# A change to a kernel

A Trainium2 kernel in raw Bass. Each change is traced through the code before it is run; then its result is given, and at the end why.

## The inputs

From the reference program:

~~~python
D_MODEL = 1024
BATCH = 1
SEQ = 512
DEPTH = 2
DEC_BATCH = 8
DEC_SEQ = 1
PAST_LEN = 2048
PAGE_SIZE = 128
N_AB_LAYERS = (DEPTH + 1) // 2
N_C_LAYERS = DEPTH // 2
FOX_HEADS = 4
FOX_DIM = 128
FOX_W = FOX_HEADS * FOX_DIM
Q_BLOCK = 128
GDN_HEADS = 4
GDN_DK = 128
GDN_DV = 128
GDN_QK_W = GDN_HEADS * GDN_DK
GDN_V_W = GDN_HEADS * GDN_DV
GDN_CONV_DIM = 2 * GDN_QK_W + GDN_V_W
CONV_W = 4
GDN_CHUNK = 64
AB_SPLITS = (FOX_W, 2 * FOX_W, 3 * FOX_W, 3 * FOX_W + FOX_HEADS,
             3 * FOX_W + FOX_HEADS + GDN_CONV_DIM,
             3 * FOX_W + FOX_HEADS + GDN_CONV_DIM + GDN_V_W,
             3 * FOX_W + FOX_HEADS + GDN_CONV_DIM + GDN_V_W + GDN_HEADS)
AB_IN = 3 * FOX_W + FOX_HEADS + GDN_CONV_DIM + GDN_V_W + 2 * GDN_HEADS
AB_MIX_W = FOX_W + GDN_V_W
RET_HEADS = 8
RET_DK = 128
RET_DV = 256
RET_QK_W = RET_HEADS * RET_DK
RET_V_W = RET_HEADS * RET_DV
RET_CHUNK = 128
C_IN = 2 * RET_QK_W + 2 * RET_V_W
ROPE_BASE = 10000.0
D_FF = 2816
EPS = 1e-6
~~~

The reference program's inputs, by name, type and shape:

~~~text
x_prompt: float32 [1, 512, 1024]
x_sample: float32 [8, 1, 1024]
cache_fox_k: float32 [1, 160, 128, 4, 128]
cache_fox_v: float32 [1, 160, 128, 4, 128]
cache_fox_logf: float32 [1, 160, 128, 4]
page_table: int32 [8, 16]
state_gdn_conv: float32 [1, 8, 3, 1536]
state_gdn_S: float32 [1, 8, 4, 128, 128]
state_ret_S: float32 [1, 8, 8, 128, 256]
norm_g: float32 [2, 3, 1024]
final_norm_g: float32 [1024]
ffn_w_gu: float32 [2, 2, 1024, 5632]
ffn_w_down: float32 [2, 2, 2816, 1024]
ab_w_in: float32 [1, 1024, 3596]
ab_w_out: float32 [1, 1024, 1024]
fox_b_f: float32 [1, 4]
gdn_conv_w: float32 [1, 4, 1536]
gdn_A_log: float32 [1, 4]
gdn_dt_bias: float32 [1, 4]
gdn_norm_g: float32 [1, 128]
c_w_in: float32 [1, 1024, 6144]
c_w_out: float32 [1, 2048, 1024]
ret_norm_g: float32 [1, 2048]
~~~

## The kernel

This version passes the check below. Parts that the changes do not touch are left out, as marked.

~~~python
from contextlib import ExitStack
import numpy as np
import concourse.bass as bass
from concourse import mybir
F32 = mybir.dt.float32
F32R = mybir.dt.float32r
I32 = mybir.dt.int32
ALU = mybir.AluOpType
ACT = mybir.ActivationFunctionType
AX = mybir.AxisListType.X
P = 128
D_MODEL, D_FF = 1024, 2816
SEQ, DEC = 512, 8
TOK = SEQ + DEC
HALF = TOK // 2
KD = D_MODEL // P
KF = D_FF // P
KH = KF // 2
NBLK = SEQ // P
FOX_HEADS = GDN_HEADS = 4
RET_HEADS, RET_DV = 8, 256
N_PAGES, N_POOL = 16, 160
CONV_W, CONV_CH = 4, 12
AB_CH = 28
EPS = 1e-6
LEVELS = 7
# ... lines 27 to 30 left out
CONST_AT = {}
# ... lines 32 to 34 left out
PAR_NORM, PAR_FINAL, PAR_CONV, PAR_GDN, PAR_RET, PAR_ROWS = 0, 48, 56, 104, 105, 121
ROW_LOGF, ROW_GC, ROW_BETA, ROW_NEGC = 0, 32, 64, 96
# ... lines 37 to 41 left out
        at, n = CONST_AT[name]
# ... lines 43 to 68 left out
class Steps:
    def __init__(self, sem, names):
        self.sem, self.names, self.next = sem, names, 0
        self.opened = 0
    def done(self, instruction, name):
        assert self.names[self.next % len(self.names)] == name, (name, self.names[self.next % len(self.names)])
        self.next += 1
        instruction.then_inc(self.sem, 1)
    def value(self, name, turn=0):
        return turn * len(self.names) + (self.names.index(name) + 1) + self.opened
    def turns(self, n):
        return len(self.names) * n + self.opened
def hold(engine, sem, value, least=1):
    if not isinstance(value, int):
        engine.wait_ge(sem, least)
    engine.wait_ge(sem, value)
def await_turns(engine, steps, n):
    hold(engine, steps.sem, steps.turns(n))
def await_step(engine, steps, name, turn=0):
    hold(engine, steps.sem, steps.value(name, turn))
def trunk_program(nc, x_prompt, x_sample, cache_k, cache_v, cache_logf, page_table, state_conv, state_gdn, state_ret,
# ... lines 90 to 95 left out
    cursor = {"main": 0}
    def at(name, shape, offset, dt=F32):
        size = 4 * int(np.prod(shape[1:]))
        assert offset % 32 == 0 and offset + size <= room, (name, offset, size, room)
        return nc.alloc_sbuf_tensor_at(name, shape, dt, offset=base + offset)
    def new(name, shape, dt=F32, area="main"):
        offset = cursor[area]
        cursor[area] = offset + -(-4 * int(np.prod(shape[1:])) // 32) * 32
        return at(name, shape, offset, dt)
    with ctx:
        def sem(name):
            return ctx.enter_context(nc.semaphore(name))
        X = new("X", [P, KD, TOK])
        IDENT = new("IDENT", [P, P])
        ONES = new("ONES", [P, P])
# ... lines 111 to 113 left out
        PAR = new("PAR", [P, P])
        RSTD = new("RSTD", [P, TOK])
        SSQ = new("SSQ", [P, TOK])
# ... lines 117 to 122 stand in the diff
        TH = new("TH", [P, TOK])
        ring_at = cursor["main"]
# ... lines 125 to 142 left out
        ACC = [ctx.enter_context(nc.psum_tensor(f"ACC{i}", [P, 2, 512], F32)) for i in range(4)]
        def bank(b, n=512):
            return ACC[b // 2][:, b % 2, 0:n]
        def halves(a):
            return a.rearrange("p (n t) -> p n t", n=2)
        consts_in = sem("consts_in")
# ... lines 149 to 154 stand in the diff
        split = sem("split")
        used = sem("used")
        tile_free = sem("tile_free")
# ... lines 158 to 160 left out
        xl_ready = sem("xl_ready")
# ... lines 162 to 168 left out
        stored = sem("stored")
        stores = [0]
        unit_at, tile_at = {}, {}
# ... lines 172 to 190 left out
        AB_Q, AB_K, AB_V, AB_CONV, AB_Z = 0, 4, 8, 12, 24
        PRJ = new("PRJ", [P, AB_CH, TOK], area="proj")
        MOH = new("MOH", [P, KD, TOK], F32R, "proj")
        MOL = new("MOL", [P, KD, TOK], F32R, "proj")
        LEV = new("LEV", [P, LEVELS, P], area="ab")
        R = new("R", [P, TOK], area="ab")
# ... lines 197 to 214 left out
        STAT = new("STAT", [P, NBLK, 4], area="fp")
        SCORE_BANK = (0, 1, 7, 5)
        KTOKS = new("KTOKS", [DEC, FOX_HEADS * P], area="fp")
        VTOKS, QTOK = RSTD[0:DEC, 0:FOX_HEADS * P], TH[0:DEC, 0:FOX_HEADS * P]
# ... lines 219 to 253 left out
        v_pe = Steps(sem("v_pe"), [f"{s}{w}" for s in range(2) for w in ("raw", "folded")])
# ... lines 255 to 263 left out
        fs_dve = Steps(sem("fs_dve"), ["suf15"] + [f"suf{g}" for g in range(14, -1, -1)]
                       + ["addlater", "qk", "scale", "addcn", "sn", "mx", "mxc", "dg", "m", "sub", "subn", "dn", "den", "rinv",
                          "norm", "normn", "vn", "add", "lo"])
        AB_UNIT, AB_TILE = unit_at["ab_in"], tile_at["ab_in"]
        AB_FREE = AB_TILE + AB_CH + 1 + 4
        SCALE = float(P) ** -0.5
        GQ, GK, GV = AB_CONV, AB_CONV + 4, AB_CONV + 8
# ... lines 271 to 277 left out
        cursor["gs"] = cursor["abwork"]
        KQ = new("KQ", [P, NJ, 2], area="gs")
        KC, QKP, EGS, VN2, W1, W2 = (new(n, [P, GDN_HEADS, DEC], area="gs") for n in ("KC", "QKP", "EGS", "VN2", "W1", "W2"))
# ... lines 281 to 286 stand in the diff
        convrows_in = sem("convrows_in")
        ss_in = sem("ss_in")
        gp_pe = Steps(sem("gp_pe"), ["prev", "tails"])
# ... lines 290 to 298 stand in the diff
        gl_act = Steps(sem("gl_act"), ["kts", "vts", "gam", "eg", "kdc", "egc"] + [f"t{n}" for n in range(1, LEVELS)]
                       + ["u", "wt", "o"])
        gl_dve = Steps(sem("gl_dve"), ["xi", "xit", "dt", "gd", "gamm", "kbt", "qet", "at", "attn", "bege", "vb", "kbe", "kd"]
                       + ["ats0", "xt0", "ats1", "x0"] + [w for n in range(1, LEVELS) for w in ([f"ats{n + 1}", f"x{n}", f"xt{n}"] if n < LEVELS - 1 else [f"xt{n}"])]
                       + ["vn", "s"])
        state_clear = sem("state_clear")
# ... lines 305 to 314 stand in the diff
        RMOH = new("RMOH", [P, RCH, TOK], F32R, "ret")
        RGATE = at("RGATE", [P, RCH, TOK], cursor["ret"])
        RMOL = new("RMOL", [P, RCH, TOK], F32R, "ret")
# ... lines 318 to 342 left out
        rm_act = Steps(sem("rm_act"), ["vt0", "vt1", "o0", "o1", "tk", "sq0", "sq1", "std", "si0", "hi0", "si1", "hi1"])
        rm_dve = Steps(sem("rm_dve"), ["kd", "att", "qd", "qsd", "qkp", "vsc", "s0", "s1", "s2", "s3", "ov", "os", "c0", "c1",
# ... lines 345 to 347 left out
        rss_stored = sem("rss_stored")
        rsp_stored = sem("rsp_stored")
# ... lines 350 to 352 left out
        def ret_turns(engine, turn):
            turn(0, 0)
            with engine.Fori(0, RET_HEADS // 2 - 1) as i:
                turn(2 * i + 1, 1)
# ... lines 357 to 363 stand in the diff
        v_pool.opened, v_pe.opened = len(v_pool.names), len(v_pe.names)
        def load_keys(engine, store, slot, first, n):
            hold(engine, prod_done, n + 1)
            for g in range(KBATCH):
                page = engine.value_load(PT_SB[0:1, bass.ds(first + g, 1)], min_val=0, max_val=N_POOL - 1)
                engine.dma_start(KPAGES[store][:, slot, g, :], cache_k[0, bass.ds(page, 1)].rearrange("a t h d -> (a t) (h d)"))\
                      .then_inc(kpage_in[slot], 16)
        block = ctx.enter_context(nc.Block())
        @block.sync
        def _(sp):
            def store(to, of):
                stores[0] += 1
                sp.dma_start(to, of).then_inc(stored, 16)
            for s in (fk_stored, fv_stored, rss_stored, rsp_stored):
                sp.sem_inc(s, 16)
            def load_unit(unit, slot, nk, source):
                hold(sp, split, unit + 1)
                sp.dma_start(RAW[:, slot, 0:nk, :], source).then_inc(raw_in[slot], 16)
# ... lines 382 to 425 left out
            slot = (AB_UNIT + AB_CH) % 2
            hold(sp, split, AB_UNIT + AB_CH + 1)
            for at_col, c0, dst_sem in ((ROW_LOGF, 3 * 512, raw_in[slot]), (ROW_GC, 3588, small_in), (ROW_BETA, 3592, small_in)):
                sp.dma_start(RAW[:, slot, 0:KD, at_col:at_col + 4], abw[:, :, c0:c0 + 4]).then_inc(dst_sem, 16)
            sp.wait_ge(gate_dve.sem, gate_dve.value("rt"))
            store(fl_prompt[0, 0].rearrange("(n p) h -> p n h", p=P), RT[:, :, ROW_LOGF:ROW_LOGF + 4])
# ... lines 432 to 439 stand in the diff
            sp.dma_start(conv_sample[0][:, CONV_W - 2, :], TAILS[CONV_W - 1:, :]).then_inc(tails_stored, 16)
            sp.wait_ge(used, AB_UNIT + AB_CH + 3)
            with sp.Fori(0, FOX_HEADS) as h:
# ... lines 443 to 448 left out
                sp.dma_start(fv_prompt[0, 0].rearrange("(n p) h d -> p n h d", p=P)[:, :, bass.ds(h, 1), :]
# ... lines 450 to 456 stand in the diff
                sp.dma_start(SS[:, h * DEC:(h + 1) * DEC, :], state_gdn[0][:, h].rearrange("b k v -> k b v")).then_inc(ss_in, 16)
            with sp.Fori(0, NBLK) as c:
                for s in range(2):
                    last, turn = 1 - s, c if s == 1 else c - 1
                    for m, steps, name in ((2, v_pool, "add2"), (3, v_pe, "raw"), (s, v_pool, "add"), (last, v_pe, "folded")):
                        await_step(sp, steps, f"{last}{name}", turn)
                        for g in range(4 * m, 4 * m + 4):
# ... lines 464 to 482 stand in the diff
            load_down(2)
# ... lines 484 to 489 left out
            sp.dma_start(DECS[:, :, :], consts[:, c0:c0 + 3 * RET_HEADS].rearrange("p (a c) -> p a c", a=3)).then_inc(ret_consts_in, 16)
            cw = c_in[0].rearrange("(k p) c -> p k c", p=P)
            V0, G0 = 2 * RET_HEADS * P, 2 * RET_HEADS * P + RET_HEADS * RET_DV
            def load_turn(h, parity):
                first = ret_first(h)
# ... lines 495 to 499 left out
                if not (isinstance(h, int) and h == 0):
                    for col in ((h - 1) * RET_DV + G0, (h - 1) * RET_DV + G0 + P):
# ... lines 502 to 515 stand in the diff
            sp.wait_ge(final_copied.sem, final_copied.value("sample"))
            store(y_sample.rearrange("b o d -> (b o) d"), YTOKS[:, :])
            sp.wait_ge(stored, 16 * stores[0])
        @block.gpsimd
        def _(pool):
            def split_unit(unit, slot, nk, raw_count):
# ... lines 522 to 526 left out
                pool.tensor_tensor(WLO[:, slot, 0:nk, :], RAW[:, slot, 0:nk, :], WHI[:, slot, 0:nk, :].bitcast(F32),
                                   ALU.subtract).then_inc(split, 1)
# ... lines 529 to 542 left out
            pool.wait_ge(fs_dve.sem, fs_dve.value("norm"))
# ... lines 544 to 566 left out
            def split_turn(h, parity):
                first = ret_first(h)
# ... lines 569 to 573 left out
            split_phase("ret_out", KD, KD // 2, 4)
            split_phase("up3", KD, KF // 2, 4)
# ... lines 576 to 586 stand in the diff
                        for n in range(2):
                            ins = pe.matmul(ACC[acc][:, n, 0:HALF], w[:, slot, k, :],
                                            a[:, k0 + k, n * HALF:(n + 1) * HALF],
                                            start=first and opens, stop=final and closes)
                ins.then_inc(used, 1)
            def statistics(r):
                pe.wait_ge(ssq_ready, SSQ_STEPS * (r + 1))
                for n in range(2):
                    ins = pe.matmul(ACC[3][:, n, 0:HALF], ONES[:, :], SSQ[:, n * HALF:(n + 1) * HALF], start=True, stop=True)
# ... lines 596 to 608 stand in the diff
                        hold(pe, tile_free, t0 + 2 * i + s + 3)
# ... lines 610 to 616 stand in the diff
            pe.wait_ge(inputs_in, 7 * 16)
            pe.transpose(bank(7, PAR_ROWS), PROWS[0:PAR_ROWS, :], IDENT[0:PAR_ROWS, 0:PAR_ROWS]).then_inc(par_turned, 1)
            for d in range(KD):
                if d >= 4:
                    pe.wait_ge(tile_free, d + 1)
                elif d == 3:
                    pe.wait_ge(par_ready, 1)
                for n in range(NBLK):
# ... lines 625 to 634 stand in the diff
            def broadcast_q(b):
                hold(pe, selb_ready, b + 1)
# ... lines 637 to 642 stand in the diff
            ins.then_inc(qtok_turned, 1)
# ... lines 644 to 651 left out
            pe.wait_ge(tile_free, AB_TILE + AB_CH + 3)
            project(AB_UNIT + AB_CH, (AB_UNIT + AB_CH) % 2, KD, 0, XH, XL)
            pe.wait_ge(tile_free, AB_FREE)
# ... lines 655 to 670 left out
            for c in range(CONV_CH):
                rows = DEC * (CONV_W - 1)
# ... lines 673 to 711 left out
            pe.wait_ge(fp_dve.sem, fp_dve.value("lo", FOX_HEADS - 1))
            for h in range(FOX_HEADS):
                pe.matmul(bank(4)[:, h * DEC:(h + 1) * DEC], IDENT[:, ROW_LOGF + h:ROW_LOGF + h + 1].broadcast_to([P, P]), R[:, SEQ:TOK], start=True, stop=True)
            pe.wait_ge(fs_dve.sem, fs_dve.value("qk"))
            fs_pe.done(pe.matmul(bank(4)[:, NDH:2 * NDH], ONES[:, :], QKS[:, :, :].rearrange("p b h -> p (b h)"), start=True, stop=True), "snew")
            pe.wait_ge(fs_dve.sem, fs_dve.value("mx"))
            fs_pe.done(pe.transpose(bank(5)[0:NDH, 0:P], MX[:, :, :].rearrange("p b h -> p (b h)"), IDENT[:, :]), "turn")
            pe.wait_ge(fs_dve.sem, fs_dve.value("dg"))
            fs_pe.done(pe.matmul(bank(6, NDH), ONES[0:NDH, :], DG[:, :], start=True, stop=True), "max")
# ... lines 721 to 732 stand in the diff
                return ins
            with pe.Fori(0, NBLK) as c:
# ... lines 735 to 791 left out
            pe.wait_ge(gl_act.sem, gl_act.value("o", NBLK - 1))
            pe.wait_ge(ss_in, 16 * GDN_HEADS)
            pe.wait_ge(gs_dve.sem, gs_dve.value("qkp"))
# ... lines 795 to 802 left out
            gs_pe.done(pe.transpose(bank(2)[0:NJ, 0:P], KC[:, :, :].rearrange("p h b -> p (h b)"), IDENT[:, :]), "kt")
            pe.wait_ge(gs_dve.sem, gs_dve.value("a3"))
            gs_pe.done(pe.transpose(bank(3)[0:NJ, 0:P], VN2[:, :, :].rearrange("p h b -> p (h b)"), IDENT[:, :]), "vt")
# ... lines 806 to 833 stand in the diff
                g, o = h - 1, 1 - p
                count = [0]
# ... lines 836 to 844 left out
                def update(n):
                    if n >= 2:
                        await_step(pe, rm_dve, f"u{n - 2}", g)
                    for b in range(2):
                        ins = pe.matmul(bank(6 + n % 2)[:, b * RET_DV:(b + 1) * RET_DV], KBLK[:, (2 * n + b) % (DEC // 2), :],
                                        KVT[:, P:3 * P], start=True, stop=True)
# ... lines 851 to 856 stand in the diff
                    hold(pe, states_stepped, g + 1)
# ... lines 858 to 866 left out
                if not is_first:
                    await_step(pe, rm_dve, "att", g)
# ... lines 869 to 893 left out
                if not is_first:
# ... lines 895 to 906 left out
                    await_step(pe, rm_act, "sq1", g)
# ... lines 908 to 912 left out
                    await_step(pe, rm_dve, "kb0", g)
# ... lines 914 to 916 left out
                    await_step(pe, rm_dve, "kb1", g)
# ... lines 918 to 926 stand in the diff
            for n in range(NBLK):
# ... lines 928 to 937 left out
        def _(act):
            def norm_chunk(r, d):
# ... lines 940 to 943 left out
                act.activation(XH[:, bass.ds(d, 1), :].rearrange("p a t -> p (a t)"),
                               X[:, bass.ds(d, 1), :].rearrange("p a t -> p (a t)"), ACT.Identity,
                               scale=PAR[:, bass.ds(PAR_NORM + KD * r + d, 1)]).then_inc(xh_ready, 1)
# ... lines 947 to 957 left out
            def deviation(r):
                act.wait_ge(stat_done, r + 1)
                act.activation(halves(RSTD[:, :]), ACC[3][:, :, 0:HALF], ACT.Sqrt, bias=EPSC[:, 0:1],
                               scale=1.0 / D_MODEL).then_inc(std_ready, 1)
            def up(f, logf_count=0):
                t0 = tile_at[f"up{f}"]
# ... lines 964 to 1021 left out
            with act.Fori(0, FOX_HEADS) as h:
                def chunk(first):
                    return PRJ[:, bass.ds(h + first, 1), 0:SEQ].rearrange("p a t -> p (a t)")
                def exponent(q):
                    await_step(act, fp_dve, f"neg{q}", h)
                    fp_act.done(act.activation(PROB[:, q, 0:(q + 1) * P], bank(SCORE_BANK[q], (q + 1) * P), ACT.Exp,
                                               bias=STAT[:, q, 1:2], accum_out=STAT[:, q, 2:3]), f"exp{q}")
# ... lines 1029 to 1044 left out
                fp_act.done(act.activation(MOH[:, bass.ds(h, 1), 0:SEQ].rearrange("p a t -> p (a t)"), bank(4), ACT.Copy), "hi")
            act.wait_ge(fk_stored, 16 * FOX_HEADS + 16)
# ... lines 1047 to 1072 stand in the diff
                await_turns(act, gl_dve, c)
                gl_act.done(act.activation(KTS[:, :, :], chunk_of(GK), ACT.Copy), "kts")
                gl_act.done(act.activation(VTS[:, :, :], chunk_of(GV), ACT.Copy), "vts")
                await_step(act, gl_dve, "gd", c)
# ... lines 1077 to 1089 left out
                await_step(act, v_pe, "1folded", c)
                act.activation(OS[:, :, bass.ds(2 * c, 2)], bank(7, 2 * FOX_HEADS).rearrange("p (s h) -> p h s", s=2), ACT.Copy).then_inc(vo_copied, 1)
            act.wait_ge(fs_dve.sem, fs_dve.value("add"))
# ... lines 1093 to 1095 left out
            gs_act.done(act.activation(BEQ[:, :, :].rearrange("p n j -> p (n j)"), bank(1, 3 * NJ), ACT.Copy), "beq")
            act.wait_ge(gs_pe.sem, gs_pe.value("kt"))
            gs_act.done(act.activation(KTK[:, :], bank(2)[0:NJ, 0:P], ACT.Copy), "kt")
# ... lines 1099 to 1111 stand in the diff
            up(1)
            norm_chunks(3)
# ... lines 1114 to 1118 left out
            def ret_turn(h, p):
                first, is_first, is_last = ret_first(h), isinstance(h, int) and h == 0, isinstance(h, int) and h == RET_HEADS
# ... lines 1121 to 1125 left out
                def gate(v):
# ... lines 1127 to 1140 left out
                if not is_first:
# ... lines 1142 to 1155 left out
                    rm_act.done(act.activation(halves(TB[:, :]), ACC[2][:, :, 0:HALF], ACT.Sqrt, bias=EPSC[:, 0:1],
                                               scale=1.0 / RET_DV), "std")
# ... lines 1158 to 1173 left out
        def _(dve):
# ... lines 1175 to 1200 left out
            def reciprocal(r):
                dve.wait_ge(std_ready, r + 1)
                dve.reciprocal(RSTD[:, :], RSTD[:, :]).then_inc(rstd_ready, 1)
                dve.wait_ge(rstd_ready, r + 1)
            def up(f):
                t0, u0 = tile_at[f"up{f}"], unit_at[f"up{f}"]
                with dve.Fori(0, KF // 2) as i:
                    for s in range(2):
# ... lines 1209 to 1214 left out
                        dve.tensor_tensor(halves(TB[:, :]), ACC[2 * s + 1][:, :, 0:HALF], halves(RSTD[:, :]),
                                          ALU.mult).then_inc(tile_free, 1)
                        hold(dve, act_ready, n + 1)
                        hold(dve, tile_free, t + 6)
                        dve.tensor_tensor(TH[:, :], TA[:, :], TB[:, :], ALU.mult).then_inc(hfull_ready, 1)
                        hold(dve, hh_ready, n + 1)
                        dve.tensor_tensor(HL[:, bass.ds(2 * i + s, 1), :].rearrange("p a t -> p (a t)"), TH[:, :],
                                          HH[:, bass.ds(2 * i + s, 1), :].rearrange("p a t -> p (a t)").bitcast(F32),
                                          ALU.subtract).then_inc(h_ready, 1)
            dve.sem_inc(tile_free, 4)
            dve.sem_inc(states_stepped, 1)
            for steps in OPENED["dve"]:
                dve.sem_inc(steps.sem, 1)
            dve.memset(ONES[:, :], 1.0).then_inc(ones_set, 1)
# ... lines 1229 to 1234 stand in the diff
            dve.wait_ge(cols_clear, 3)
            dve.memset(COLS[ROW_GC:ROW_GC + 4, 2:3], -1.0).then_inc(cols_clear, 1)
# ... lines 1237 to 1241 left out
            for d in range(KD + 1):
# ... lines 1243 to 1247 left out
                dve.tensor_copy(X[:, d, 0:SEQ], ACC[d % 4][:, 0, 0:SEQ]).then_inc(x_part, 1)
# ... lines 1249 to 1397 left out
            chain(dve.tensor_tensor(DEN[:, :, :], bank(7, NDH).rearrange("p (b h) -> p b h", h=FOX_HEADS), SN[:, :, :], ALU.add), "den")
            chain(dve.reciprocal(DEN[:, :, :], DEN[:, :, :]), "rinv")
# ... lines 1400 to 1415 stand in the diff
            with dve.Fori(0, NBLK) as c:
# ... lines 1417 to 1441 left out
                gl_dve.done(dve.tensor_tensor(AT[:, :, :], heads_of(4), GAM[:, :, :], ALU.mult), "at")
# ... lines 1443 to 1483 left out
            chain(dve.tensor_tensor(OS[:, :, :], OS[:, :, :], OT[:, :, :], ALU.add), "add")
            dve.wait_ge(fs_act.sem, fs_act.value("hi"))
# ... lines 1486 to 1493 left out
            def chain_g(ins, name):
                gs_dve.done(ins, name)
                dve.wait_ge(gs_dve.sem, gs_dve.value(name))
# ... lines 1497 to 1506 left out
            chain_g(dve.tensor_tensor(W1[:, :, :], read[:, :, :, 1], EGS[:, :, :], ALU.mult), "o1")
# ... lines 1508 to 1536 stand in the diff
            up(1)
# ... lines 1538 to 1543 left out
            def ret_turn(h, p):
                first, is_first, is_last = ret_first(h), isinstance(h, int) and h == 0, isinstance(h, int) and h == RET_HEADS
                g, o = h - 1, 1 - p
                K_SCALE = float(P) ** -0.5
                def scaled(n, out):
                    hold(dve, used, RU + first + n + 3)
                    dve.tensor_tensor(halves(out), ACC[n % 2][:, :, 0:HALF], halves(RSTD[:, :]), ALU.mult).then_inc(tile_free, 1)
# ... lines 1551 to 1578 left out
                def gate(v):
# ... lines 1580 to 1607 left out
                            rm_dve.done(dve.tensor_copy(SALL[0][:, :], kv), "s0")
# ... lines 1609 to 1681 left out
~~~

## The check

Each version is built for the chip and then run in the instruction-level simulator with its race detector on. The run must end, and the outputs must be finite and agree with the reference within bounds. A version can fail by a data race, a semaphore race, a deadlock, NaN or inf, wrong values, a read of memory that it has not written, or a refusal by the build. The simulator fills memory that was never written with NaN and refuses most reads of bytes that still belong to an earlier tile. The race detector takes semaphore waits and drains, with what follows from them, as order. Queue order serves between TensorE's matmuls and transposes, except in the row-tile case below; on another engine it does not order a compute instruction's write after an earlier compute instruction's read, whatever the distance. It also counts as data races, when nothing orders them, two engines on one PSUM bank and 32-partition quadrant, reads included; two matmuls from different row tiles of one tiling mode into one bank and quadrant; and two Pool instructions in which different Q7 cores both read or both write the same 16 partitions, the cores being counted from each operand's start partition. A wait on an engine's compute instruction covers its earlier compute instructions. Most reads of SBUF or PSUM bytes last written under another tensor's name are refused, padding included.

## Change 1, to the kernel above

~~~diff
--- before.py
+++ after.py
@@ -117,6 +117,7 @@
         SQ = new("SQ", [P, TOK])
         EPSC = new("EPSC", [P, 4])
         ZERO = new("ZERO", [P, 1, 1])
+        ROWSEL = new("ROWSEL", [P, 104])
         COLS = new("COLS", [P, 4])
         TA = new("TA", [P, TOK])
         TB = new("TB", [P, TOK])
@@ -149,6 +150,7 @@
         inputs_in = sem("inputs_in")
         cols_clear = sem("cols_clear")
         ones_set = sem("ones_set")
+        rowsel_set = sem("rowsel_set")
         raw_in = [sem("raw_in0"), sem("raw_in1")]
         zero_set = sem("zero_set")
         hi_split = sem("hi_split")
@@ -281,6 +283,12 @@
         BEQ = new("BEQ", [P, 3, NJ], area="gs")
         KTK, VTK = (new(n, [NJ, P], area="gs") for n in ("KTK", "VTK"))
         VBD = new("VBD", [NJ, 2, DEC, P], area="gs")
+        ROWSEL_ONE, NORM_ROWS = 35, 64
+        SQH = at("SQH", [P, 2 * GDN_HEADS, TOK], cursor["abwork"])
+        SQO, NRM = (at(n, [P, GDN_HEADS, TOK], cursor["abwork"] + a) for n, a in (("SQO", 12 * 1024), ("NRM", 12 * 1024 + 4 * GDN_HEADS * TOK)))
+        assert cursor["gs"] <= cursor["abwork"] + 12 * 1024
+        def row_select(r):
+            return ROWSEL[:, ROWSEL_ONE - r:ROWSEL_ONE - r + NORM_ROWS]
         KDC, EGC, BEGE = (new(n, [P, GDN_HEADS], area="ab") for n in ("KDC", "EGC", "BEGE"))
         tails_stored = sem("tails_stored")
         gdn_stored = sem("gdn_stored")
@@ -290,9 +298,9 @@
         gp_act = Steps(sem("gp_act"), ["prev", "tail0", "tail1", "tail2"])
         cv_dve = Steps(sem("cv_dve"), ["z", "p3", "s0", "p2", "s1", "p1", "s2", "w3"])
         cv_act = sem("cv_act")
-        ln_act = Steps(sem("ln_act"), ["sq0", "sq1", "std0", "std1"])
-        ln_pe = Steps(sem("ln_pe"), ["sum0", "sum1"])
-        ln_dve = Steps(sem("ln_dve"), ["inv0", "mul0", "inv1", "mul1"])
+        ln_act = Steps(sem("ln_act"), ["sqq", "sqk", "stdq", "stdk"])
+        ln_pe = Steps(sem("ln_pe"), ["sum"] + [f"b{j}" for j in range(2 * GDN_HEADS)])
+        ln_dve = Steps(sem("ln_dve"), ["inv"] + [f"mul{j}" for j in range(2 * GDN_HEADS)])
         gl_pe = Steps(sem("gl_pe"), ["gcb", "bb", "ktok", "vtok", "a", "qk"]
                       + ["t0"] + [f"{w}{n}" for n in range(1, LEVELS) for w in (("t", "x", "xt") if n < LEVELS - 1 else ("t", "xt"))]
                       + ["u", "wt", "ws", "o", "s"])
@@ -305,10 +313,10 @@
         gs_pe = Steps(sem("gs_pe"), ["r", "bc", "kt", "vt"] + [f"up{h}" for h in range(GDN_HEADS)])
         gs_act = Steps(sem("gs_act"), ["egs", "beq", "kt", "vt"])
         gs_dve = Steps(sem("gs_dve"), ["kq0", "kq1", "kc", "qkp", "a1", "a2", "a3", "o1", "o2", "o3"]
-                       + [f"{w}{h}" for h in range(GDN_HEADS) for w in ("bd", "s")])
+                       + ["bd0", "bd1", "s0", "bd2", "s1", "bd3", "s2", "s3"])
         go_act = Steps(sem("go_act"), ["sq", "std", "hi"])
-        go_pe = Steps(sem("go_pe"), ["sum"])
-        go_dve = Steps(sem("go_dve"), ["inv", "norm", "gate", "lo"])
+        go_pe = Steps(sem("go_pe"), ["sum"] + [f"b{j}" for j in range(GDN_HEADS)])
+        go_dve = Steps(sem("go_dve"), ["inv"] + [f"norm{j}" for j in range(GDN_HEADS)] + ["gate", "lo"])
         FOX_PROBS = fs_dve.value("vn")
         FOX_END = fs_dve.value("lo")
         RCH = 2 * RET_HEADS
@@ -357,7 +365,7 @@
                 turn(2 * i + 2, 0)
             turn(RET_HEADS - 1, 1)
             turn(RET_HEADS, 0)
-        OPENED = {"act": (gl_act,), "dve": (gl_dve, ln_dve, go_dve)}
+        OPENED = {"act": (gl_act,), "dve": (gl_dve,)}
         for group in OPENED.values():
             for steps in group:
                 steps.opened = 1
@@ -432,8 +440,8 @@
             sp.wait_ge(gate_dve.sem, gate_dve.value("rts"))
             store(fl_sample.rearrange("a b o h -> (a b o) h"), RTS[:, ROW_LOGF:ROW_LOGF + 4])
             sp.wait_ge(fs_act.sem, fs_act.value("vtok"))
-            store(fk_sample[0].rearrange("b o h d -> (b o) (h d)"), KTOKS[:, :])
-            store(fv_sample[0].rearrange("b o h d -> (b o) (h d)"), VTOKS)
+            sp.dma_start(fk_sample[0].rearrange("b o h d -> (b o) (h d)"), KTOKS[:, :]).then_inc(tails_stored, 16)
+            sp.dma_start(fv_sample[0].rearrange("b o h d -> (b o) (h d)"), VTOKS).then_inc(tails_stored, 16)
             store(conv_sample[0][:, 0:CONV_W - 2, :], state_conv[0][:, 1:CONV_W - 1, :])
             sp.wait_ge(gp_act.sem, gp_act.value("tail2"))
             sp.dma_start(conv_prompt[0, 0], TAILS[0:CONV_W - 1, :]).then_inc(tails_stored, 16)
@@ -450,7 +458,7 @@
                              .rearrange("p n a d -> p n (a d)"), VT).then_inc(fv_stored, 16)
             sp.wait_ge(fk_stored, 16 * FOX_HEADS + 16)
             sp.wait_ge(fv_stored, 16 * FOX_HEADS + 16)
-            sp.wait_ge(tails_stored, 32)
+            sp.wait_ge(tails_stored, 64)
             sp.wait_ge(sum_done, DEC * N_PAGES // KBATCH + 1)
             sp.wait_ge(fs_dve.sem, FOX_PROBS)
             for h in range(GDN_HEADS):
@@ -464,19 +472,22 @@
                             page = sp.value_load(PT_SB[0:1, bass.ds(2 * N_PAGES * c + (N_PAGES * s + g), 1)], min_val=0, max_val=N_POOL - 1)
                             sp.dma_start(VPAGES[:, g, :], cache_v[0, bass.ds(page, 1)].rearrange("a t h d -> (a t) (h d)"))\
                               .then_inc(vpage_in[m], 16)
+            abo = ab_out[0].rearrange("(k p) c -> p k c", p=P)
+            def load_out(i):
+                for s in range(2):
+                    load_unit(unit_at["ab_out"] + 2 * i + s, (unit_at["ab_out"] + s) % 2, KD,
+                              abo[:, :, bass.ds(2 * P * i + P * s, P)])
+            sp.wait_ge(v_pe.sem, v_pe.value("1folded", NBLK - 1))
+            load_out(0)
             sp.wait_ge(gl_dve.sem, gl_dve.value("s", NBLK - 1))
             store(gs_prompt[0, 0].rearrange("h k v -> k h v"), STATE[:, :, :])
             for h in range(GDN_HEADS):
                 sp.wait_ge(gs_dve.sem, gs_dve.value(f"s{h}"))
                 store(gs_sample[0][:, h].rearrange("b k v -> k b v"), SS[:, h * DEC:(h + 1) * DEC, :])
-            gdn_stores = stores[0]
-            sp.wait_ge(stored, 16 * gdn_stores)
+            sp.wait_ge(stored, 16 * stores[0])
             sp.sem_inc(gdn_stored, 1)
-            abo = ab_out[0].rearrange("(k p) c -> p k c", p=P)
-            with sp.Fori(0, KD // 2) as i:
-                for s in range(2):
-                    load_unit(unit_at["ab_out"] + 2 * i + s, (unit_at["ab_out"] + s) % 2, KD,
-                              abo[:, :, bass.ds(2 * P * i + P * s, P)])
+            with sp.Fori(1, KD // 2) as i:
+                load_out(i)
             load_up(1)
             load_down(1)
             load_up(2)
@@ -502,14 +513,14 @@
                         load_unit(RU + first + n, (RU + n) % 2, KD, cw[:, :, bass.ds(col, P)])
                         n += 1
             ret_turns(sp, load_turn)
-            sp.wait_ge(rsp_stored, 16 * RET_HEADS + 16)
-            sp.wait_ge(rss_stored, 16 * RET_HEADS + 16)
             co = c_out[0].rearrange("(s k p) c -> p s k c", p=P, k=KD)
             with sp.Fori(0, KD // 2) as i:
                 for s in range(4):
                     load_unit(unit_at["ret_out"] + 4 * i + s, (unit_at["ret_out"] + s) % 2, KD,
                               co[:, s % 2, :, bass.ds(2 * P * i + P * (s // 2), P)])
             load_up(3)
+            sp.wait_ge(rsp_stored, 16 * RET_HEADS + 16)
+            sp.wait_ge(rss_stored, 16 * RET_HEADS + 16)
             load_down(3)
             sp.wait_ge(final_copied.sem, final_copied.value("tok3"))
             store(y_prompt[0].rearrange("(n p) d -> p n d", p=P), YTOK[:, :, :])
@@ -576,11 +587,13 @@
             split_phase("down3", KH, KD // 2, 4)
         @block.tensor
         def _(pe):
-            def project(unit, slot, nk, acc, hi, lo, k0=0, last=True, ready=None):
+            def project(unit, slot, nk, acc, hi, lo, k0=0, last=True, ready=None, late=None):
                 hold(pe, split, unit + 3)
                 for k in range(nk):
                     if ready is not None:
                         pe.wait_ge(ready[0], ready[1] + k0 + k)
+                    if late is not None and k0 + k == late[0]:
+                        pe.wait_ge(late[1], late[2])
                     first = k == 0 and k0 == 0
                     final = last and k == nk - 1
                     for w, a, opens, closes in ((WHI, hi, True, False), (WHI, lo, False, False), (WLO, hi, False, True)):
@@ -596,13 +609,18 @@
                 ins.then_inc(stat_done, 1)
             def up(f):
                 u0, t0, r = unit_at[f"up{f}"], tile_at[f"up{f}"], NORM_OF[f"up{f}"]
-                with pe.Fori(0, KF // 2) as i:
+                def two_pairs(i, first=False):
                     for s in range(4):
-                        hold(pe, tile_free, t0 + 4 * i + s + 1)
-                        if s == 2:
+                        hold(pe, tile_free, t0 + s + 3 if first and s < 2 else t0 + 4 * i + s + 1)
+                        if first and s == 3:
                             pe.wait_ge(std_ready, r + 1)
                         project(u0 + 4 * i + s, (u0 + s) % 2, KD, s, XH, XL, ready=(xl_ready, KD * r + 1))
-            def down(name, hi, lo, nk, per_chunk, ready):
+                        if first and s == 0:
+                            statistics(r)
+                two_pairs(0, first=True)
+                with pe.Fori(1, KF // 2) as i:
+                    two_pairs(i)
+            def down(name, hi, lo, nk, per_chunk, ready, late=None):
                 u0, t0 = unit_at[name], tile_at[name]
                 with pe.Fori(0, KD // 2) as i:
                     for s in range(2):
@@ -610,7 +628,7 @@
                         for m in range(per_chunk):
                             n = per_chunk * s + m
                             project(u0 + 2 * per_chunk * i + n, (u0 + n) % 2, nk, s, hi, lo, k0=nk * m,
-                                    last=m == per_chunk - 1, ready=ready)
+                                    last=m == per_chunk - 1, ready=ready, late=late)
             pe.sem_inc(used, 2)
             pe.sem_inc(v_pe.sem, v_pe.opened)
             pe.wait_ge(consts_in, 64)
@@ -625,10 +643,8 @@
                     pe.transpose(ACC[d % 4][:, 0, n * P:(n + 1) * P], XTOK[:, n, d * P:(d + 1) * P], IDENT[:, :])
                 pe.transpose(ACC[d % 4][:, 1, 0:DEC], XTOKS[:, d * P:(d + 1) * P], IDENT[0:DEC, 0:DEC]).then_inc(loaded_turned, 1)
             pe.wait_ge(tile_free, KD + 4)
-            statistics(0)
             up(0)
             down("down0", HH, HL, KH, 2, (h_ready, 1))
-            statistics(1)
             def project_ab(f, s):
                 hold(pe, tile_free, AB_TILE + f + 3)
                 project(AB_UNIT + f, (AB_UNIT + s) % 2, KD, s % 2, XH, XL, ready=(xl_ready, KD + 1))
@@ -637,6 +653,8 @@
                 pe.matmul(bank(4), SELB, QTOK, start=True, stop=True).then_inc(qb_ready, 1)
             for f in range(4):
                 project_ab(f, f)
+                if f == 0:
+                    statistics(1)
             pe.wait_ge(tile_free, AB_TILE + 8)
             for h in range(FOX_HEADS):
                 ins = pe.transpose(bank(5)[0:DEC, h * P:(h + 1) * P], PRJ[:, AB_Q + h, SEQ:TOK], IDENT[:, :])
@@ -721,12 +739,24 @@
             pe.wait_ge(fs_dve.sem, fs_dve.value("dn"))
             fs_pe.done(pe.matmul(bank(7, NDH), ONES[:, :], DEN[:, :, :].rearrange("p b h -> p (b h)"), start=True, stop=True), "den")
             pe.wait_ge(fs_dve.sem, fs_dve.value("norm"))
-            with pe.Fori(0, GDN_HEADS) as h:
-                for m, tile in enumerate((SQ, SSQ)):
-                    await_step(pe, ln_act, f"sq{m}", h)
-                    for n in range(2):
-                        ins = pe.matmul(ACC[1 + m][:, n, 0:HALF], ONES[:, :], tile[:, n * HALF:(n + 1) * HALF], start=True, stop=True)
-                    ln_pe.done(ins, f"sum{m}")
+            pe.wait_ge(rowsel_set, 2)
+            for j in range(2 * GDN_HEADS):
+                r = j if j < GDN_HEADS else 32 + j - GDN_HEADS
+                pe.wait_ge(ln_act.sem, ln_act.value("sqq" if j < GDN_HEADS else "sqk"))
+                for n in range(2):
+                    ins = pe.matmul(ACC[0][0:NORM_ROWS, n, 0:HALF], row_select(r), SQH[:, j, n * HALF:(n + 1) * HALF],
+                                    start=j == 0, stop=j == 2 * GDN_HEADS - 1)
+            ln_pe.done(ins, "sum")
+            pe.wait_ge(ln_dve.sem, ln_dve.value("inv"))
+            for j in range(2 * GDN_HEADS):
+                r = j if j < GDN_HEADS else 32 + j - GDN_HEADS
+                if j >= 3:
+                    pe.wait_ge(ln_dve.sem, ln_dve.value(f"mul{j - 3}"))
+                for n in range(2):
+                    ins = pe.matmul(ACC[1 + j % 3][:, n, 0:HALF], IDENT[0:NORM_ROWS, r:r + 1].broadcast_to([NORM_ROWS, P]),
+                                    TA[0:NORM_ROWS, n * HALF:(n + 1) * HALF], start=True, stop=True)
+                ln_pe.done(ins, f"b{j}")
+            pe.wait_ge(ln_dve.sem, ln_dve.value(f"mul{2 * GDN_HEADS - 1}"))
             def per_head(b, left, right, start=True, stop=True):
                 for h in range(GDN_HEADS):
                     ins = pe.matmul(bank(b)[:, h * P:(h + 1) * P], left(h), right(h), start=start, stop=stop)
@@ -806,28 +836,37 @@
             pe.wait_ge(gs_act.sem, gs_act.value("vt"))
             for h in range(GDN_HEADS):
                 pe.wait_ge(gs_dve.sem, gs_dve.value(f"bd{h}"))
+                if h >= 2:
+                    pe.wait_ge(gs_dve.sem, gs_dve.value(f"s{h - 2}"))
                 for n in range(2):
                     ins = pe.matmul(ACC[2 + h % 2][:, n, :], KTK[:, :], VBD[:, h % 2, 4 * n:4 * n + 4, :].rearrange("j b d -> j (b d)"),
                                     start=True, stop=True)
                 gs_pe.done(ins, f"up{h}")
+            pe.wait_ge(go_act.sem, go_act.value("sq"))
+            for j in range(GDN_HEADS):
+                for n in range(2):
+                    ins = pe.matmul(ACC[0][0:NORM_ROWS, n, 0:HALF], row_select(j), SQO[:, j, n * HALF:(n + 1) * HALF],
+                                    start=j == 0, stop=j == GDN_HEADS - 1)
+            go_pe.done(ins, "sum")
             pe.wait_ge(gs_dve.sem, gs_dve.value(f"s{GDN_HEADS - 1}"))
-            with pe.Fori(0, GDN_HEADS) as h:
-                await_step(pe, go_act, "sq", h)
+            pe.wait_ge(go_dve.sem, go_dve.value("inv"))
+            for j in range(GDN_HEADS):
+                if j >= 2:
+                    pe.wait_ge(go_dve.sem, go_dve.value(f"norm{j - 2}"))
                 for n in range(2):
-                    ins = pe.matmul(ACC[0][:, n, 0:HALF], ONES[:, :], SQ[:, n * HALF:(n + 1) * HALF], start=True, stop=True)
-                go_pe.done(ins, "sum")
-            pe.wait_ge(go_dve.sem, go_dve.value("lo", GDN_HEADS - 1))
+                    ins = pe.matmul(ACC[2 + j % 2][:, n, 0:HALF], IDENT[0:NORM_ROWS, j:j + 1].broadcast_to([NORM_ROWS, P]),
+                                    TA[0:NORM_ROWS, n * HALF:(n + 1) * HALF], start=True, stop=True)
+                go_pe.done(ins, f"b{j}")
+            pe.wait_ge(fs_dve.sem, FOX_END)
             with pe.Fori(0, KD // 2) as i:
                 for s in range(2):
                     hold(pe, tile_free, tile_at["ab_out"] + 2 * i + s + 3)
-                    project(unit_at["ab_out"] + 2 * i + s, (unit_at["ab_out"] + s) % 2, KD, s, MOH, MOL)
-            statistics(2)
+                    project(unit_at["ab_out"] + 2 * i + s, (unit_at["ab_out"] + s) % 2, KD, s, MOH, MOL,
+                            late=(FOX_HEADS, go_dve.sem, go_dve.value("lo")))
             up(1)
             down("down1", HH, HL, KH, 2, (h_ready, KF + 1))
-            statistics(3)
             up(2)
             down("down2", HH, HL, KH, 2, (h_ready, 2 * KF + 1))
-            statistics(4)
             pe.wait_ge(ret_consts_in, 64)
             def ret_turn(h, p):
                 first, is_first, is_last = ret_first(h), isinstance(h, int) and h == 0, isinstance(h, int) and h == RET_HEADS
@@ -851,6 +890,8 @@
                     rm_pe.done(ins, f"r{n}")
                 if not is_last:
                     tile()
+                if is_first:
+                    statistics(4)
                 if not is_first:
                     hold(pe, tile_free, RTILE + first + 4)
                     await_step(pe, rp_dve, "k", g)
@@ -918,9 +959,7 @@
                     update(2)
                     update(3)
             ret_turns(pe, ret_turn)
-            pe.wait_ge(rm_dve.sem, rm_dve.value("lo1", RET_HEADS - 1))
-            down("ret_out", RMOH, RMOL, KD, 2, None)
-            statistics(5)
+            down("ret_out", RMOH, RMOL, KD, 2, None, late=(RCH - 2, rm_dve.sem, rm_dve.value("lo1", RET_HEADS - 1)))
             up(3)
             down("down3", HH, HL, KH, 2, (h_ready, 3 * KF + 1))
             statistics(6)
@@ -1047,26 +1086,26 @@
             act.wait_ge(fv_stored, 16 * FOX_HEADS + 16)
             def whole(chunk):
                 return PRJ[:, bass.ds(chunk, 1), :].rearrange("p a t -> p (a t)")
+            def channels(first, count):
+                return PRJ[:, first:first + count, :]
             act.wait_ge(cv_dve.sem, cv_dve.value("w3", CONV_CH - 1))
-            with act.Fori(0, CONV_CH + GDN_HEADS) as c:
-                act.activation(whole(c + AB_CONV), whole(c + AB_CONV), ACT.Silu).then_inc(cv_act, 1)
+            act.activation(channels(GQ, 2 * GDN_HEADS), channels(GQ, 2 * GDN_HEADS), ACT.Silu).then_inc(cv_act, 1)
             act.wait_ge(fs_dve.sem, fs_dve.value("sub"))
             sc = SC[:, :, :, :].rearrange("p b g h -> p (b g h)")
             fs_act.done(act.activation(sc, sc, ACT.Exp), "exp")
             act.wait_ge(fs_dve.sem, fs_dve.value("subn"))
             sn = SN[:, :, :].rearrange("p b h -> p (b h)")
             fs_act.done(act.activation(sn, sn, ACT.Exp), "expn")
-            act.wait_ge(cv_act, CONV_CH + GDN_HEADS)
-            with act.Fori(0, GDN_HEADS) as h:
-                for m, (tile, chunk) in enumerate(((SQ, GQ), (SSQ, GK))):
-                    await_turns(act, ln_dve, h)
-                    ln_act.done(act.activation(tile[:, :], whole(h + chunk), ACT.Square), f"sq{m}")
-                for m, (tile, chunk) in enumerate(((TA, GQ), (TB, GK))):
-                    await_step(act, ln_pe, f"sum{m}", h)
-                    ln_act.done(act.activation(halves(tile[:, :]), ACC[1 + m][:, :, 0:HALF], ACT.Sqrt,
-                                               bias=EPSC[:, 1 - m:2 - m], scale=float(P) if m == 0 else 1.0), f"std{m}")
-            act.wait_ge(ln_dve.sem, ln_dve.value("mul1", GDN_HEADS - 1))
-            act.wait_ge(tails_stored, 32)
+            act.wait_ge(tails_stored, 64)
+            act.wait_ge(cv_act, 1)
+            ln_act.done(act.activation(SQH[:, 0:GDN_HEADS, :], channels(GQ, GDN_HEADS), ACT.Square), "sqq")
+            ln_act.done(act.activation(SQH[:, GDN_HEADS:, :], channels(GK, GDN_HEADS), ACT.Square), "sqk")
+            act.activation(channels(GV, 2 * GDN_HEADS), channels(GV, 2 * GDN_HEADS), ACT.Silu).then_inc(cv_act, 1)
+            act.wait_ge(ln_pe.sem, ln_pe.value("sum"))
+            for rows, c, scale, name in ((slice(0, 32), 1, float(P), "stdq"), (slice(32, NORM_ROWS), 0, 1.0, "stdk")):
+                ln_act.done(act.activation(halves(TA[rows, :]), ACC[0][rows, :, 0:HALF], ACT.Sqrt, bias=EPSC[rows, c:c + 1], scale=scale), name)
+            act.wait_ge(ln_dve.sem, ln_dve.value(f"mul{2 * GDN_HEADS - 1}"))
+            act.wait_ge(tails_stored, 64)
             with act.Fori(0, NBLK) as c:
                 def chunk_of(first):
                     return PRJ[:, first:first + GDN_HEADS, bass.ds(c * P, P)]
@@ -1099,13 +1138,12 @@
             act.wait_ge(gs_pe.sem, gs_pe.value("vt"))
             gs_act.done(act.activation(VTK[:, :], bank(3)[0:NJ, 0:P], ACT.Copy), "vt")
             act.wait_ge(gs_dve.sem, gs_dve.value("o3"))
-            with act.Fori(0, GDN_HEADS) as h:
-                await_turns(act, go_dve, h)
-                go_act.done(act.activation(SQ[:, :], whole(h + GQ), ACT.Square), "sq")
-                await_step(act, go_pe, "sum", h)
-                go_act.done(act.activation(halves(TA[:, :]), ACC[0][:, :, 0:HALF], ACT.Sqrt, bias=EPSC[:, 0:1], scale=1.0 / P), "std")
-                await_step(act, go_dve, "gate", h)
-                go_act.done(act.activation(MOH[:, bass.ds(h + FOX_HEADS, 1), :].rearrange("p a t -> p (a t)"), TH[:, :], ACT.Copy), "hi")
+            go_act.done(act.activation(SQO[:, :, :], channels(GQ, GDN_HEADS), ACT.Square), "sq")
+            act.wait_ge(go_pe.sem, go_pe.value("sum"))
+            go_act.done(act.activation(halves(TA[0:NORM_ROWS, :]), ACC[0][0:NORM_ROWS, :, 0:HALF], ACT.Sqrt,
+                                       bias=EPSC[0:NORM_ROWS, 0:1], scale=1.0 / P), "std")
+            act.wait_ge(go_dve.sem, go_dve.value("gate"))
+            go_act.done(act.activation(MOH[:, FOX_HEADS:, :], NRM[:, :, :], ACT.Copy), "hi")
             act.wait_ge(gdn_stored, 1)
             norm_chunks(2)
             deviation(2)
@@ -1229,6 +1267,9 @@
             dve.memset(EPSC[:, 0:1], EPS).then_inc(ones_set, 1)
             dve.memset(EPSC[:, 1:2], P * EPS).then_inc(ones_set, 1)
             dve.memset(EPSC[:, 2:3], 1.0).then_inc(ones_set, 1)
+            dve.memset(ROWSEL[:, :], 0.0).then_inc(rowsel_set, 1)
+            dve.wait_ge(rowsel_set, 1)
+            dve.memset(ROWSEL[:, ROWSEL_ONE:ROWSEL_ONE + 1], 1.0).then_inc(rowsel_set, 1)
             dve.memset(COLS[:, 0:2], 0.0).then_inc(cols_clear, 1)
             dve.memset(COLS[:, 2:3], 1.0).then_inc(cols_clear, 1)
             dve.memset(COLS[:, 3:4], 0.0).then_inc(cols_clear, 1)
@@ -1400,16 +1441,14 @@
             chain(dve.tensor_tensor(SC[:, :, :, :], SC[:, :, :, :], over_pages(DEN), ALU.mult), "norm")
             chain(dve.tensor_tensor(SN[:, :, :], SN[:, :, :], DEN[:, :, :], ALU.mult), "normn")
             chain(dve.tensor_tensor(OT[:, :, :].rearrange("p h b -> p b h"), by_head(AB_V), SN[:, :, :], ALU.mult), "vn")
-            dve.wait_ge(cv_act, CONV_CH + GDN_HEADS)
-            with dve.Fori(0, GDN_HEADS) as h:
-                for m, (tile, chunk) in enumerate(((TA, GQ), (TB, GK))):
-                    await_step(dve, ln_act, f"std{m}", h)
-                    ln_dve.done(dve.reciprocal(tile[:, :], tile[:, :]), f"inv{m}")
-                    await_step(dve, ln_dve, f"inv{m}", h)
-                    x = PRJ[:, bass.ds(h + chunk, 1), :].rearrange("p a t -> p (a t)")
-                    ln_dve.done(dve.tensor_tensor(x, x, tile[:, :], ALU.mult), f"mul{m}")
-            dve.wait_ge(tails_stored, 32)
-            dve.wait_ge(ln_dve.sem, ln_dve.value("mul1", GDN_HEADS - 1))
+            dve.wait_ge(ln_act.sem, ln_act.value("stdk"))
+            ln_dve.done(dve.reciprocal(TA[0:NORM_ROWS, :], TA[0:NORM_ROWS, :]), "inv")
+            for j in range(2 * GDN_HEADS):
+                dve.wait_ge(ln_pe.sem, ln_pe.value(f"b{j}"))
+                x = halves(PRJ[:, GQ + j, :])
+                ln_dve.done(dve.tensor_tensor(x, ACC[1 + j % 3][:, :, 0:HALF], x, ALU.mult), f"mul{j}")
+            dve.wait_ge(tails_stored, 64)
+            dve.wait_ge(ln_dve.sem, ln_dve.value(f"mul{2 * GDN_HEADS - 1}"))
             dve.wait_ge(lev_in, 16)
             dve.memset(STATE[:, :, :], 0.0).then_inc(state_clear, 1)
             dve.wait_ge(state_clear, 1)
@@ -1508,29 +1547,32 @@
             chain_g(dve.tensor_tensor(W2[:, :, :], VN2[:, :, :], grid(BEQ[:, 2, :]), ALU.mult), "o2")
             chain_g(dve.tensor_tensor(new_tokens(GQ), W1[:, :, :], W2[:, :, :], ALU.add), "o3")
             dve.wait_ge(gs_act.sem, gs_act.value("vt"))
-            for h in range(GDN_HEADS):
+            def own_rows(h):
                 if h >= 2:
                     dve.wait_ge(gs_pe.sem, gs_pe.value(f"up{h - 2}"))
                 gs_dve.done(dve.tensor_tensor(VBD[:, h % 2, :, :], VTK[:, None, :].broadcast_to([NJ, DEC, P]),
                                               IDENT[0:NJ, h * DEC:(h + 1) * DEC][:, :, None].broadcast_to([NJ, DEC, P]), ALU.mult), f"bd{h}")
+            own_rows(0)
+            own_rows(1)
+            for h in range(GDN_HEADS):
                 dve.wait_ge(gs_pe.sem, gs_pe.value(f"up{h}"))
                 for b in range(DEC):
                     ins = dve.scalar_tensor_tensor(out=SS[:, h * DEC + b, :], in0=SS[:, h * DEC + b, :], scalar=EGS[:, h, b:b + 1],
                                                    in1=ACC[2 + h % 2][:, b // 4, (b % 4) * P:(b % 4 + 1) * P], op0=ALU.mult, op1=ALU.add)
                 gs_dve.done(ins, f"s{h}")
-            with dve.Fori(0, GDN_HEADS) as h:
-                def whole(chunk):
-                    return PRJ[:, bass.ds(h + chunk, 1), :].rearrange("p a t -> p (a t)")
-                await_step(dve, go_act, "std", h)
-                go_dve.done(dve.reciprocal(TA[:, :], TA[:, :]), "inv")
-                await_step(dve, go_dve, "inv", h)
-                go_dve.done(dve.scalar_tensor_tensor(out=TB[:, :], in0=whole(GQ), scalar=PAR[:, PAR_GDN:PAR_GDN + 1], in1=TA[:, :],
-                                                     op0=ALU.mult, op1=ALU.mult), "norm")
-                await_step(dve, go_dve, "norm", h)
-                go_dve.done(dve.tensor_tensor(TH[:, :], TB[:, :], whole(AB_Z), ALU.mult), "gate")
-                await_step(dve, go_act, "hi", h)
-                go_dve.done(dve.tensor_tensor(MOL[:, bass.ds(h + FOX_HEADS, 1), :].rearrange("p a t -> p (a t)"), TH[:, :],
-                                              MOH[:, bass.ds(h + FOX_HEADS, 1), :].rearrange("p a t -> p (a t)").bitcast(F32), ALU.subtract), "lo")
+                if h + 2 < GDN_HEADS:
+                    own_rows(h + 2)
+            dve.wait_ge(go_act.sem, go_act.value("std"))
+            go_dve.done(dve.reciprocal(TA[0:NORM_ROWS, :], TA[0:NORM_ROWS, :]), "inv")
+            for j in range(GDN_HEADS):
+                dve.wait_ge(go_pe.sem, go_pe.value(f"b{j}"))
+                go_dve.done(dve.scalar_tensor_tensor(out=halves(NRM[:, j, :]), in0=ACC[2 + j % 2][:, :, 0:HALF], scalar=PAR[:, PAR_GDN:PAR_GDN + 1],
+                                                     in1=halves(PRJ[:, GQ + j, :]), op0=ALU.mult, op1=ALU.mult), f"norm{j}")
+            dve.wait_ge(go_dve.sem, go_dve.value(f"norm{GDN_HEADS - 1}"))
+            dve.wait_ge(cv_act, 2)
+            go_dve.done(dve.tensor_tensor(NRM[:, :, :], NRM[:, :, :], PRJ[:, AB_Z:AB_Z + GDN_HEADS, :], ALU.mult), "gate")
+            dve.wait_ge(go_act.sem, go_act.value("hi"))
+            go_dve.done(dve.tensor_tensor(MOL[:, FOX_HEADS:, :], NRM[:, :, :], MOH[:, FOX_HEADS:, :].bitcast(F32), ALU.subtract), "lo")
             dve.wait_ge(gdn_stored, 1)
             update("ab_out", 1.0, 1)
             reciprocal(2)
~~~

### Trace

1. Hunks in order.
- ROWSEL [P,104] joins "main" (416 B) and `rowsel_set` is added.
- SQH, SQO and NRM are placed over `cursor["abwork"]`, with `row_select`.
- The step lists of ln, gs_dve and go change, and OPENED loses ln_dve and go_dve.
- SP: two sample stores count on `tails_stored` (now 64), `load_out(0)` comes early, the rss/rsp waits move after `load_up(3)`.
- PE: `late` argument, statistics after the first tile, batched q/k norm through ACC[0] and ACC[1..3], gs waits, batched output norm, early ab_out and ret_out.
- ACT: three-dimensional Silu and Square, row-wise Sqrt.
- DVE: ROWSEL memsets, PSUM multiplies, own_rows, batched gate.

2. ROWSEL. The slice is 35−r to 99−r. For r=0 it is 35:99, for r=3 it is 32:96, for r=35 it is 0:64, all within 104. The one sits at column 35, hence at output row r. The whole tensor is zeroed, `rowsel_set` 1 is awaited, the column is set, and PE waits 2. Both the first read and the write order are covered.

3. Sum matmuls. Is each bank opened once? `start=j == 0` holds for n=0 (bank 0) and n=1 (bank 1), one start per bank. Seven further matmuls accumulate into each, and M=64 covers quadrants 0 and 1. Rows 4..31 and 36..63 get a sum of 0, so Sqrt gives sqrt(bias), positive, and the reciprocal is finite. The scale and bias pairs match the old ones: q uses P and EPSC column 1, k uses 1.0 and column 0. The slices 0:32 and 32:64 have equal start partitions in input, bias and output.

4. Broadcast. The left operand is `IDENT[0:NORM_ROWS, r:r+1]` spread to 128 columns, the right is TA rows 0..63, so every output row is TA[r]. TA is fully written in those rows before "inv", and PE waits "inv". j=0,1,2 use ACC[1],[2],[3]; j=3 waits mul0; j=7 uses ACC[2] and waits mul4, whose tile was also ACC[2]. DVE reads one PSUM tensor and one SBUF tensor, which is legal.

5. Could ACC[0] or ACC[3] still be read when this starts? Banks 6 and 7 hold "max" and "den", consumed by "m" and the den add, both before "norm", on which PE waits. Score banks 0, 1, 5, 7 were read before `fp_dve.value("lo", FOX_HEADS - 1)`. At the end PE waits mul7 before the chunk loop reuses banks.

6. Silu order. The first Silu covers chunks 12..19, the second 20..27, which includes Z at 24. Square waits `cv_act` 1. V readers in the chunk loop: mul7 follows b7, inv, stdk, and stdk stands after the second Silu on ACT, so a wait on it covers that Silu. Gate waits `cv_act` 2 directly. DVE writes q/k only after stdk, which covers both Squares. Both squares and Silus stay within 4160 elements per partition.

7. SQH over abwork (16640 B). ACT writes it after "subn" and `tails_stored` 64, while DVE may still run dn through vn on DEN, SN and SC. Does SQH lie over those? Their allocation lines are left out. The printed evidence is that KTOKS and the tails are awaited first, by four DMAs of 16: fk_sample, fv_sample, conv_prompt, conv_sample. That reaches exactly 64, and all four precede later SP waits. No printed line shows an overlap with DEN or SN; this remains open.

8. gs steps. The DVE order is bd0, bd1, s0, bd2, s1, bd3, s2, s3, equal to the list. own_rows(2) waits up0 before it overwrites VBD slot 0; PE up2 waits bd2 and s0 before ACC[2] again. up3 waits s1. No cycle: s0 needs up0, which needs only bd0.

9. Output norm. gs bytes: KQ 256, six of 128, BEQ 384, KTK and VTK 1024, VBD 8192, in total 10624, below 12288, so the assert holds and EGS and VBD stay clear of SQO. ACT squares after o3; the last reads of bank 0 (`read` at o1) and bank 1 (BEQ) precede that. b0..b3 alternate ACC[2] and ACC[3], after s3 and with norm{j−2}. The gate waits norm3, hi waits gate, lo waits hi, so each same-engine read has a semaphore. Whether SS or STATE lies under SQO or NRM is in left-out lines.

10. ab_out. PE waits FOX_END, then k=0..3 read fox chunks; at k=4 `late` waits go "lo". The last PE work that go needs, b3, is already issued, so there is no cycle. ACC[0] was read by ACT's std, which precedes "inv", awaited by PE.

11. `load_out(0)`. It waits the last "1folded", then `load_unit` holds split. The wait fits VPAGES lying in the weight ring. SS would have to be elsewhere; its place is not printed. The Pool split follows the RAW arrival.

12. Statistics after tile 0. Tile 0 needs XL; XH is scaled by PAR only and norm_chunks(2) stands before deviation(2) on ACT, while DVE runs update before reciprocal(2), so tile 0 does not visibly need the statistic. Then s=3 writes ACC[3] after std_ready. First-trip holds are t0+3, t0+4, t0+3, t0+4: two-bank reuse counts, correct after a two-bank phase. Trips 1..10 use t0+4i+s+1. ACC[3] itself was released: DVE's product from it precedes h_ready, awaited by down; for up(1), go "lo" covers it; for up(3), lo1 of head 7; for up(0), `tile_free` KD+4. In the retention phase and ab_in, statistics follow a tile in ACC[0], with no user of ACC[3] between.

13. ret_out. late is (14, lo1 of head 7): nk=8, m=1, k=6, the first chunk of head 7. Earlier chunks come from heads up to 6, whose lo precedes the head-7 DVE steps already awaited by PE (kb1). Fine.

14. The rss/rsp waits now stand after `load_up(3)`. HH and HL writes of up3 therefore no longer follow the last state stores through SP. Do HH or HL cover the stored states? Those allocations are left out. If they did, this would be a data race; the wait still guards load_down(3) and what follows it.

15. Removed OPENED entries: ln_dve and go_dve have no awaits by turn left in the printed code, and `sem_inc` loops over OPENED, so the counts agree. A left-out wait on the old `cv_act` count of 16 or old ln names cannot be excluded, though the moved waits all appear.

16. Weighing. Every printed count, bank and step closes. What is open is placement: SQH under DVE's late fox steps, and the states under HH after the moved waits. The riskiest new access is ACT's Square into SQH. The forecast is a pass, with a data race as the main alternative.

Verdict before the run: it passes the check (chance of passing: 70 in 100).

### Result

The version passed the check.

## Why change 1 passed

A near version failed with a data race:

~~~text
PsumBankConflict: PSUM bank conflict (core 0): PE WRITE(ACC0) and the earlier DVE READ(ACC0) both use PSUM bank 0, partitions 0-31, and nothing orders them: the earlier instruction is DVE instruction #754 and engine PE is only synchronized with DVE instructions through #751.
[cut]
~~~

From that version to this one:

~~~diff
--- before.py
+++ after.py
@@ -612,5 +612,5 @@
                 def two_pairs(i, first=False):
                     for s in range(4):
-                        hold(pe, tile_free, t0 + 4 * i + s + 1)
+                        hold(pe, tile_free, t0 + s + 3 if first and s < 2 else t0 + 4 * i + s + 1)
                         if first and s == 3:
                             pe.wait_ge(std_ready, r + 1)
~~~

The weakest place is the first trip of `up`. Its tiles use ACC0 to ACC3, but the `down` and `ab_out` phases before it alternate ACC0 and ACC1.

`tile_free` starts four ahead, so the wait `t0 + 4 * i + s + 1` proves free the tile four back. For s=0 that is tile t0−4, while ACC0's last tile is t0−2, freed at t0+3. ACC1's is t0−1, freed at t0+4. The line `t0 + s + 3 if first and s < 2` asks for exactly these.

The kernel before the change used the weaker count safely. There `statistics(2)`, `statistics(3)` or `statistics(5)` stood before `up`, and its wait on `ssq_ready` likely followed the DVE updates that read those tiles (lines left out). The change puts statistics after tile 0, whose `xl_ready` wait at k=0 asks for only one chunk of the phase.

The near version kept the weaker count. Its message shows PE writing ACC0 with DVE's read #754 unordered, PE synchronized only through #751. Which `up` call it was is not printed; one after a two-bank phase is likely.

The deciding rule, in the check and the message, is that two engines on one PSUM bank and quadrant need an order; the Trainium skill's PSUM page calls such a collision a hardware error.

The trace in hindsight. The forecast was right. Step 12 decided it: holds "t0+3, t0+4" recount as the frees of tiles t0−2 and t0−1. It did not say that the moved statistics had been the earlier guard, and step 16 ranked the SQH write as riskier. 

Steps 5, 9 and 13 rest partly on left-out lines: the readers of banks 6 and 0, and the order of the retention steps. Steps 7, 9, 11 and 14 left placements open, and step 15 possible old waits. The pass settles for the simulator that no flagged race or hang comes from them. It does not print the addresses.

To carry over. When a statistics step is moved behind a phase's first tile, recount that tile's buffer wait against the previous phase's rotation: four accumulators after two need the last two frees, not the free four tiles back.
